# A change to a kernel

A Trainium2 kernel in raw Bass. Each change is traced through the code before it is run; then its result is given, and at the end why.

## The inputs

From the reference program:

~~~python
D_MODEL = 1024
BATCH = 1
SEQ = 256
DEPTH = 2
GRID_W = 64
CTX_LEN = 256
N_MIXERS = 2
HEAD_DIM = 64
NORM_EPS = 1e-6
ATTN_SCALE = HEAD_DIM ** -0.5
A_HEADS = 16
A_KV_HEADS = 4
A_GROUP = A_HEADS // A_KV_HEADS
A_WIDTH = A_HEADS * HEAD_DIM
A_KV_WIDTH = A_KV_HEADS * HEAD_DIM
A_IN = 2 * A_WIDTH + 2 * A_KV_WIDTH
ROPE_THETA = 10000.0
ROPE_AXIS_DIM = HEAD_DIM // 2
ROPE_HALF = ROPE_AXIS_DIM // 2
Q_BLOCK = 128
B_HEADS = 16
B_WIDTH = B_HEADS * HEAD_DIM
B_IN = 4 * B_WIDTH
WIN_R = 8
WIN_C = 16
N_A_LAYERS = (DEPTH + N_MIXERS - 1) // N_MIXERS
N_B_LAYERS = DEPTH // N_MIXERS
N_HEADS = 16
HEAD_DIM_2 = D_MODEL // N_HEADS
MOBA_BLOCK = 256
MOBA_TOPK = 3
N_BUCKETS = 32
MAX_DISTANCE = 128
D_FF = 2816
N_EXPERTS = 8
TOP_K = 2
D_FF_EXPERT = 3584
N_DENSE = (DEPTH + 1) // 2
N_MOE = DEPTH // 2
RMS_EPS = 1e-6
NEG_BIG = -1e30
_drawn_inputs = setup_inputs
def setup_inputs(seed=0):
    out = dict(first_inputs(seed))
    for name, value in second_inputs(seed + 1).items():
        if name != "x":
            out[name + "_2"] = value
    return out
def setup_inputs(seed=0):
    import zlib
    import numpy as np
    out = dict(_drawn_inputs(seed))
    spreads = {}
    factors = {'norm_g': 8.0,
     'a_q_norm_g': 4.456,
     'a_k_norm_g': 8.0,
     'b_rpb': 34.095,
     'final_norm_2': 7.937}
    for name, (base, spread) in spreads.items():
        noise = np.random.default_rng([zlib.crc32(name.encode()), seed]).standard_normal(out[name].shape)
        drawn = base * np.exp(spread * noise) if base else spread * noise
        out[name] = __import__('jax').numpy.asarray(drawn.astype(out[name].dtype))
    for name, factor in factors.items():
        out[name] = (out[name] * factor).astype(out[name].dtype)
    return out
~~~

## The kernel

This version passes the check below. Parts that the changes do not touch are left out, as marked.

~~~python
from contextlib import ExitStack
import numpy as np
import concourse.bass as bass
from concourse import mybir
ALU = mybir.AluOpType
ACT = mybir.ActivationFunctionType
AX = mybir.AxisListType
F32 = mybir.dt.float32
F32R = mybir.dt.float32r
I32 = mybir.dt.int32
U32 = mybir.dt.uint32
P = 128
D = 1024
CH = D // P
TOK = 256
TT = TOK // P
HEADS, HD = 16, 64
PAIRS = HEADS // 2
KVH = 4
GRID_W = 64
GROWS = TOK // GRID_W
RPB_R, RPB_C = 15, 31
# ... lines 23 to 28 left out
MODS = [(0, (0, 2)), (0, (1, 3)), (0, (4, 5)), (1, (0, 2)), (1, (1, 3)), (1, (4, 5))]
NEG = -1e30
EPS = 1e-6
T5W = 384
HF = FF // 256
# ... lines 34 to 41 stand in the diff
    inv = f(10000.0) ** (-np.arange(0, 32, 2, dtype=f) / f(32))
    ang = np.stack([(tok // GRID_W).astype(f)[:, None] * inv, (tok % GRID_W).astype(f)[:, None] * inv], 1)
# ... lines 44 to 62 left out
def build(nc, A, out):
    scratch = nc.dram_tensor("t5_rows", [HEADS, T5W], F32, kind="Internal").ap()
# ... lines 65 to 70 left out
    units, at, unit_at = [], {}, {}
# ... lines 72 to 74 left out
        rows, cols = slice(half * 512, half * 512 + 512), slice(cb * 512, cb * 512 + 512)
        units.append((w[rows, cols].rearrange("(c p) n -> p c n", p=P), 4))
    def columns(name, w, blocks):
        for cb in blocks:
# ... lines 79 to 85 left out
        l, blocks = MODS[q]
# ... lines 87 to 89 left out
        for cb in range(w.shape[1] // 512):
# ... lines 91 to 106 left out
        at[name] = len(units)
        for half in range(2):
# ... lines 109 to 132 left out
    blocks_of = {"a_in": [4] * 5, "a_out": [4] * 2, "b_in": [4] * 8, "b_out": [2] * 2, "qkv0": [4, 4, 2, 4, 4, 2],
                 "o0": [2] * 2, "qkv1": [4, 4, 2, 4, 4, 2], "o1": [2] * 2}
    group_engine, group_at = [], {}
# ... lines 136 to 140 left out
    def beyond(m, n):
        return whole_units[min(splits_before(m + 1) + n, len(whole_units)) - 1] + 1
    for name in ("mod0", "a_in", "a_out", "b_in", "b_out", "qkv0", "o0", "ff", "qkv1", "o1"):
        group_at[name] = len(group_engine)
        def mod_used(q, *which):
            l, blocks = MODS[q]
# ... lines 147 to 150 left out
        if name == "mod0":
            single = mod_used(0, 0, 1)
# ... lines 153 to 160 stand in the diff
            continue
        if name in ("o0", "o1"):
            for cb, n in enumerate(blocks_of[name]):
# ... lines 164 to 168 left out
        for pos, n in enumerate(blocks_of[name]):
            cb = QKV_ORDER[pos] if name in ("qkv0", "qkv1") else pos
# ... lines 171 to 177 stand in the diff
                single += mod_used(*mods_between[name, pos])
            if (name, pos) in mods_after:
                single += mod_used(*mods_after[name, pos])
    last_unit = {k: unit_at[k, len(v) - 1, 1] for k, v in blocks_of.items()}
    last_unit["ff"] = ff_at[2, HF - 1]
    filled = {"s": ("qkv0", "o0"), "m": ("qkv1", "o1")}
# ... lines 184 to 186 left out
    def fill(st, j, part=None):
        name = filled[st][0]
        if not 0 <= j < len(PIECES):
            return []
        steps = [(name, pos, half, i) for pos in (2, 3, 4, 5) for half in range(2) for i in range(blocks_of[name][pos])]
        first = sum(sum(c) for c in PIECES[:j])
        if part is None:
            return steps[first:first + sum(PIECES[j])]
        first += sum(PIECES[j][:part])
        return steps[first:first + PIECES[j][part]]
    def pairs_at(j, part=None):
        parts = OUT_PAIRS.get(j, ([], [], []))
        return parts[part] if part is not None else parts[0] + parts[1] + parts[2]
    def step_unit(name, pos, half):
        return unit_at[name, QKV_ORDER[pos] if name in ("qkv0", "qkv1") else pos, half]
# ... lines 202 to 215 left out
    def emptied_by(g):
        return group_engine[g], group_engine[:g + 1].count(group_engine[g])
    top = ExitStack()
    with top:
        semaphores = {}
        def sem(name):
            if name not in semaphores:
                semaphores[name] = top.enter_context(nc.semaphore(name))
            return semaphores[name]
        def sb(name, shape, dt=F32, ctx=top):
            return ctx.enter_context(nc.sbuf_tensor(name, shape, dt))
        bank = [top.enter_context(nc.psum_tensor(f"bank{i}", [P, 512], F32)) for i in range(8)]
        xs = sb("xs", [P, 2 * TT, D])
# ... lines 229 to 231 left out
        negstrict = ident[:, K_NEGS:K_END]
# ... lines 233 to 242 stand in the diff
        router_w = sb("router_w", [P, CH, EXP])
# ... lines 244 to 251 left out
        h_hi = sb("h_hi", [P, CH, 2 * TOK], F32R, ahead)
        h_lo = sb("h_lo", [P, CH, 2 * TOK], F32R, ahead)
        prob = sb("prob", [P, 3, 512], F32, ahead)
        prob_t = sb("prob_t", [P, 2, 512], F32, ahead)
        work = sb("work", [P, 4, 512], F32, ahead)
# ... lines 257 to 286 left out
        q_2 = sb("q_2", [P, PAIRS, TOK], F32, lay_2)
        k_2 = sb("k_2", [P, PAIRS, TOK], F32, lay_2)
        v_2 = sb("v_2", [P, TT, D], F32, lay_2)
# ... lines 290 to 293 left out
        hid_s = sb("hid_s", [P, 2, 512], F32, lay_2)
        hid_f = sb("hid_f", [P, 2, 512], F32, lay_2)
# ... lines 296 to 351 left out
        def x_done_in(name, t=TT - 1):
            return emptied["dve"], emptied_by(group_at[name] + sum(blocks_of[name]) - 1)[1] - (TT - 1 - t)
        def wait_used(eng, m):
            name, n = used_by[m]
            eng.wait_ge(sem(name), n)
# ... lines 357 to 381 left out
        product = sem("group_product_ready")
        emptied = {"act": sem("bank_emptied_act"), "dve": sem("bank_emptied_dve")}
# ... lines 384 to 414 left out
        def value_operand(st, h, chunk):
            if st == "a":
                return v_a[:, chunk, h // 4 * HD:h // 4 * HD + HD]
# ... lines 418 to 428 stand in the diff
            signals[role] = {st: len(plans[st]) for st in "absm"}
        for role in ("gated", "out_hi", "out_lo"):
            signals[role] = {st: plans[st][-1][2] + 1 for st in "absm"}
        stage_sem = {role: sem(role) for role in signals}
        def reached(st, role, n):
            stages = list(signals[role])
            return stage_sem[role], sum(signals[role][s] for s in stages[:stages.index(st)]) + n
# ... lines 436 to 463 left out
            return bank[7 if q else 3]
# ... lines 465 to 470 stand in the diff
        def group_starts(st):
# ... lines 472 to 527 left out
                    sp.wait_ge(sem("f1_x_done"), 2)
# ... lines 529 to 558 left out
        def _(act):
            state = {"split": 0}
            def load(dst, src, name, n=16):
                act.dma_start(dst, src).then_inc(sem(name), n)
            vec = work[:, 0, 0:P]
            rows = [(V_C, A["c"].rearrange("l (c p) -> (l c) p", p=P)),
                    (V_C + CH, A["c_ctx"].rearrange("(c p) -> c p", p=P)),
# ... lines 566 to 572 stand in the diff
            load(spread, A["spread"], "spread_landed")
            load(work[:, 1, 0:4 * HD], A["once"], "constants_landed")
            load(work[0:BUCKETS, 2, 0:T5W], A["onehot"], "t5_landed")
# ... lines 576 to 578 left out
            def split(upto):
                while state["split"] < min(upto, NS):
                    m = state["split"]
                    state["split"] += 1
                    if m not in whole_units:
                        continue
                    act.wait_ge(*raw_landed(m))
                    if splits_before(m) >= NSPLIT:
                        wait_used(act, whole_units[splits_before(m) - NSPLIT])
                    nc.scalar.activation(w_hi[:, split_slot(m), :], raw_unit(m), ACT.Copy).then_inc(hi_ready, 1)
# ... lines 589 to 608 left out
            def norm_squares(st, tiles, x_done):
                for t in range(tiles):
# ... lines 611 to 613 left out
                    nc.scalar.activation(prob[:, 1:3, :].rearrange("p a n -> p (a n)"), xs[:, t, :], ACT.Square,
                                         accum_out=stat[:, t:t + 1]).then_inc(stage_sem["squares"], 1)
            def norm(st, tiles, x_done, read_before, midway=None):
                if x_done:
                    norm_squares(st, tiles, x_done)
                if read_before is not None:
                    wait_used(act, read_before)
                l = {"n0": 0, "n1": 1}.get(st)
                for c in range(CH):
                    if midway and c == CH // 2:
                        midway()
                    if l is not None and c % 2:
                        act.wait_ge(*reached(st, "transposed", c + 1))
                        act.wait_ge(sem("gain_ready"), 2 * l + c // 4 + 1)
                        if c >= 2:
                            act.wait_ge(*reached(st, "h_lo", c - 1))
                        for w in range(tiles // TT):
                            cols = slice(w * TOK, (w + 1) * TOK)
                            last = nc.scalar.activation(work[:, c % 2, cols], bank[4 + c % 4][:, cols], ACT.Identity,
                                                        bias=mod[:, l, c, w:w + 1], scale=gain[:, l, c, w:w + 1])
                        last.then_inc(sem("h_full_odd"), 1)
                        act.wait_ge(sem("h_full_odd"), CH // 2 * l + c // 2 + 1)
# ... lines 636 to 641 stand in the diff
                act.wait_ge(product, g + 1)
                evac(cb, i, bank[g % 4]).then_inc(emptied["act"], 1)
            def linear(name, blocks, evac, after=None):
                for pos in range(blocks):
                    split(beyond(step_unit(name, pos, 1), 2))
                    for i in range(blocks_of[name][pos]):
                        evacuate(name, pos, i, evac)
                    if after:
                        after(pos)
            def attention_by_two(st):
                plan = plans[st]
                ends, n = group_ends(st), len(plan)
                for j in range(n // 2 + 6):
# ... lines 655 to 673 left out
                    if u in ends:
                        p = ends[u]
                        act.wait_ge(*reached(st, "gated", p + 1))
                        nc.scalar.activation(attended(0, st, p), gated_half(p), ACT.Copy).then_inc(stage_sem["out_hi"], 1)
            def attention_filled(st, evac):
                if st == "s":
# ... lines 680 to 686 stand in the diff
                    evacuate_part(j - 1, 2)
# ... lines 688 to 721 left out
                            nc.scalar.activation(weight_slot(i), weight_slot(i), ACT.Exp).then_inc(stage_sem["prob"], 1)
                    split(units_by(st, j))
            norm_squares("n0", 4, lambda t: (sem("x_landed"), 32))
# ... lines 725 to 761 left out
            norm_squares("n1", 4, lambda t: (sem("a_x_done"), 5 + t))
            split(beyond(last_unit["a_out"], 2))
            norm("n1", 4, None, last_unit["a_out"])
            def flipped(b):
                return b[:, 0:TOK].rearrange("p (t n) -> p t n", t=TT)[:, :, ::-1]
            def evac_b(cb, i, b):
# ... lines 768 to 775 left out
                return nc.scalar.activation(z_b[:, c, :], b[:, 0:TOK], ACT.Silu)
            linear("b_in", 8, evac_b, lambda cb: mods("b_in", cb))
# ... lines 778 to 823 stand in the diff
                    act.wait_ge(*x_done(t))
                    if t:
                        act.wait_ge(*reached(st, "squares", t))
                    nc.scalar.activation(scratch(t), xs[:, t, :], ACT.Square, accum_out=stat[:, t:t + 1]).then_inc(stage_sem["squares"], 1)
# ... lines 828 to 891 left out
        def _(dve):
            state = {"split": 0}
            last_count = {}
            def then(ins, name):
                last_count[name] = last_count.get(name, 0) + 1
                ins.then_inc(sem(name), 1)
                dve.wait_ge(sem(name), last_count[name])
            def split(upto):
                while state["split"] < min(upto, NS):
                    m = state["split"]
                    state["split"] += 1
                    if m not in whole_units:
                        continue
                    dve.wait_ge(hi_ready, splits_before(m + 1))
                    nc.vector.tensor_tensor(w_lo[:, split_slot(m), :], raw_unit(m),
                                            w_hi[:, split_slot(m), :].bitcast(F32), ALU.subtract).then_inc(lo_ready, 1)
                while state["split"] < NS and state["split"] not in whole_units:
                    state["split"] += 1
# ... lines 910 to 956 left out
            def roots(st, tiles):
                dve.wait_ge(*reached(st, "squares", tiles))
                v, r = stat[:, 4:4 + tiles], stat[:, 8:8 + tiles]
                nc.vector.tensor_scalar(v, stat[:, 0:tiles], 1.0 / D, EPS, ALU.mult, ALU.add).then_inc(stage_sem["mean"], 1)
                dve.wait_ge(*reached(st, "root", 1))
                return r
            def norm_diag(st, tiles):
# ... lines 964 to 969 stand in the diff
                if read_before is not None:
                    wait_used(dve, read_before)
                width = tiles * P
                shared = shift is not None
                def rest(c):
                    dve.wait_ge(*reached(st, "h_hi", c + 1))
# ... lines 976 to 978 left out
                                            h_hi[:, c, 0:width].bitcast(F32), ALU.subtract).then_inc(stage_sem["h_lo"], 1)
                for c in range(CH):
# ... lines 981 to 989 left out
                    for w in range(tiles // TT):
                        cols = slice(w * TOK, (w + 1) * TOK)
# ... lines 992 to 997 left out
                    last.then_inc(stage_sem["h_full"], 1)
# ... lines 999 to 1012 left out
            def attention_by_two(st, gate, read_before):
# ... lines 1014 to 1016 left out
                for j in range(n // 2 + 7):
# ... lines 1018 to 1042 left out
                            last.then_inc(stage_sem["prob"], 1)
                    u = 2 * (j - 6) + 1
                    if u in ends:
# ... lines 1046 to 1048 left out
                        nc.vector.tensor_tensor(attended(1, st, p), gated_half(p), attended(0, st, p).bitcast(F32), ALU.subtract)\
                          .then_inc(stage_sem["out_lo"], 1)
                    u = 2 * (j - 4) + 1
                    if u in ends:
                        p = ends[u]
                        dve.wait_ge(*reached(st, "mixed", u + 1))
                        if p >= 2:
                            dve.wait_ge(*reached(st, "out_hi", p - 1))
# ... lines 1057 to 1062 stand in the diff
                    if raw_free_at is not None and earlier < raw_free_at <= state["split"]:
                        dve.wait_ge(lo_ready, splits_before(raw_free_at))
                        for _ in range(4):
                            dve.nop().then_inc(x_raw_free, 1)
# ... lines 1067 to 1072 stand in the diff
                            dve.wait_ge(*reached(st, "out_hi", p - 1))
                            dve.wait_ge(*reached(st, "out_lo", p - 1))
                        gate(p, bank[O_BANK[st][0]][:, 0:TOK], gated_half(p)).then_inc(stage_sem["gated"], 1)
# ... lines 1076 to 1114 left out
                    if st == "m" and units_now:
# ... lines 1116 to 1119 left out
                        for i in units_now:
                            for g, (t, q0, k0, nk, c0) in enumerate(segs):
# ... lines 1122 to 1127 stand in the diff
                for cb in range(2):
                    split(at[name] + 4 if name in ("o0", "o1") else beyond(unit_at[name, cb, 1], 1 if (name, cb) == ("a_out", 1) else 2))
                    cols = slice(cb * 512, (cb + 1) * 512)
                    for t in range(tiles):
                        g = g0 + cb * tiles + t
                        dve.wait_ge(product, g + 1)
# ... lines 1134 to 1137 left out
                        if gates:
                            tmp = work[:, g % 2, :]
                            if g - g0 >= 2:
                                dve.wait_ge(sem(st + "_x_done"), g - g0 - 1)
                            ins = nc.vector.tensor_tensor(tmp, bank[g % 4][:], gate_b[:, gates(t), cols], ALU.mult)
                            ins.then_inc(emptied["dve"], 1)
                            dve.wait_ge(emptied["dve"], emptied_by(g)[1])
                            ins = nc.vector.tensor_tensor(x, x, tmp, ALU.add)
                        else:
                            ins = nc.vector.tensor_tensor(x, x, bank[g % 4][:], ALU.add)
# ... lines 1148 to 1153 stand in the diff
            def second_half():
                split(unit_at["a_in", 0, 1] + 1)
# ... lines 1156 to 1159 left out
            for cb in range(5):
# ... lines 1161 to 1169 left out
                for tt in range(4):
                    j = 4 * cb + tt
                    sq, qn = prob_t[:, 0, 0:w], work[:, 0, 0:w]
                    src = prob[:, j % 3, 0:w]
# ... lines 1174 to 1227 left out
            dve.wait_ge(emptied["act"], emptied_by(group_at["b_in"] + 31)[1])
            attention_by_two("b", gate_bx, last_unit["b_in"])
# ... lines 1230 to 1261 stand in the diff
                nc.vector.tensor_tensor(hid_lo[:, j % 2, :], hid_f[:, j % 2, :], hid_hi[:, j % 2, :].bitcast(F32), ALU.subtract)\
# ... lines 1263 to 1280 stand in the diff
            attention_filled("m", unflip_copy, NS - 1)
# ... lines 1282 to 1393 left out
            def visit(v, last):
# ... lines 1395 to 1397 left out
                for n, kind, j, half in visit_steps(last):
# ... lines 1399 to 1417 left out
                    if kind == 2 and j == NJ - 1:
                        dve.wait_ge(sem("y_hi_ready"), v * 2 + half + 1)
                        cols = slice(half * 512, (half + 1) * 512)
# ... lines 1421 to 1437 left out
        @block.gpsimd
# ... lines 1439 to 1445 stand in the diff
            for j in range(12):
                heads = 8 if j < 8 else 4
# ... lines 1448 to 1450 left out
            for w in range(2):
                pool.dma_start(gate_b[:, w, :], bass.AP(A["b_mod"].tensor, 2 * D, [[0, P], [1, D]])).then_inc(sem("gate_bias_landed"), 16)
            pool.wait_ge(sem("a_x_done"), 8)
            pool.dma_start(gate_b[:, 0, :], bass.AP(A["b_mod"].tensor, 5 * D, [[0, P], [1, D]])).then_inc(sem("gate_bias_1_landed"), 16)
            pool.dma_start(gate_b[:, 1, :], bass.AP(A["final_norm_g"].tensor, 0, [[0, P], [1, D]]))\
                .then_inc(sem("final_gain_landed"), 16)
# ... lines 1457 to 1467 left out
            pool.wait_ge(sem("f1_x_done"), 2)
            pool.dma_start(gate_b[:, 0, :], bass.AP(A["ffn_norm_2"].tensor, D, [[0, P], [1, D]])).then_inc(sem("ffn_gain_landed"), 16)
# ... lines 1470 to 1490 left out
        def _(pe):
            def three(out_, a_hi, a_lo, b_hi, b_lo, start, stop):
# ... lines 1493 to 1499 stand in the diff
            nc.tensor.matmul(bank[7][0:HEADS, 0:T5W], work[0:BUCKETS, 3, 0:HEADS], work[0:BUCKETS, 2, 0:T5W],
                             start=True, stop=True).then_inc(sem("t5_rows"), 1)
            def mod_unit(q, s, half):
                l, blocks = MODS[q]
# ... lines 1504 to 1529 left out
            def norm_chunks(st, tiles, chunks):
                for c in chunks:
# ... lines 1532 to 1538 left out
                    last.then_inc(stage_sem["transposed"], 1)
            def norm(st, tiles):
# ... lines 1541 to 1546 stand in the diff
                    pe.wait_ge(lo_ready, splits_before(m + 1))
# ... lines 1548 to 1551 left out
                if half == 0 and g >= 4:
                    pe.wait_ge(emptied[emptied_by(g - 4)[0]], emptied_by(g - 4)[1])
                b = bank[g % 4]
                for c in range(4):
# ... lines 1556 to 1559 left out
                    if form[0] == "rows":
                        cols = slice(form[1] * P, (form[1] + 1) * P)
                        ins = three(b[:], h_hi[:, k, cols], h_lo[:, k, cols], hi[:, c, :], lo[:, c, :], first_, last_)
                    else:
                        cols = slice(form[1] * P, (form[1] + 1) * P)
# ... lines 1565 to 1570 left out
            def linear(name, blocks, forms, after=None, st=None, between=None, begin=0):
                for cb in range(begin, blocks):
                    for half in range(2):
                        for i, f in enumerate(forms(cb)):
                            half_group(name, cb, half, i, f, reached(st, "h_lo", CH) if st and cb == 0 and half else None)
                            if between:
                                between(cb, half, i)
                    if after:
                        after(cb)
# ... lines 1580 to 1582 left out
            def qkv_form(pos, i):
                return ("rows", i) if pos in (2, 5) else ("cols", i, TOK)
            def out_pair(st, p, cb):
# ... lines 1586 to 1592 stand in the diff
                pe.wait_ge(*reached(st, "out_lo", p + 1))
# ... lines 1594 to 1602 left out
            def attention_by_two(st):
                plan = plans[st]
                starts, n = group_starts(st), len(plan)
                for j in range(n // 2 + 4):
# ... lines 1607 to 1627 left out
                    if 0 <= v < n:
# ... lines 1629 to 1635 left out
                        for t, chunk, c, first, end in pieces:
                            for u in (v, v + 1):
# ... lines 1638 to 1640 left out
                                if (t, chunk, c, first, end) == pieces[-1]:
                                    last.then_inc(stage_sem["mixed"], 1)
                pe.wait_ge(*reached(st, "out_lo", max(group_ends(st).values()) + 1))
            def attention_filled(st):
# ... lines 1645 to 1651 stand in the diff
                    for p, cb in pairs_at(j, part):
                        out_pair(st, p, cb)
                def turn(u):
                    pe.wait_ge(*reached(st, "prob", u + 1))
                    if u:
                        pe.wait_ge(*reached(st, "prob_t", u))
                    source = weight_slot(u) if st == "s" else prob_slot(u)
                    for c in range(T5W // P):
                        last = nc.tensor.transpose(bank[T_BANK[st][0]][:, c * P:(c + 1) * P], source[:, c * P:(c + 1) * P], eye)
                    last.then_inc(stage_sem["prob_turned"], 1)
# ... lines 1662 to 1756 left out
            pe.wait_ge(emptied["act"], emptied_by(group_at["b_in"] + 31)[1])
            pe.wait_ge(sem("mod_row_ready"), 6)
            attention_by_two("b")
# ... lines 1760 to 1778 stand in the diff
                            ins = three(bank[4 + 2 * t + half][:], hid_hi[:, j % 2, tok], hid_lo[:, j % 2, tok], hi[:, c, n], lo[:, c, n],
                                        j == 0 and c == 0, j == HF - 1 and c == 1)
                        if j == HF - 1 and (t, half) != (1, 1):
                            ins.then_inc(sem("ff_out_ready"), 1)
                ins.then_inc(w_used, 1)
            for j in range(HF):
                for kind in (1, 3):
# ... lines 1786 to 1788 left out
                    who, n = emptied_by(g - 4)
                    pe.wait_ge(emptied[who], n)
# ... lines 1791 to 1807 stand in the diff
            for i in range(6):
# ... lines 1809 to 1874 left out
                def turn(j):
                    pe.wait_ge(sem("act_f_ready"), v * NJ + j + 1)
                    for c in range(4):
                        ins = nc.tensor.transpose(bank[2][:, c * P:(c + 1) * P], act_f[:, c * P:(c + 1) * P], eye)
                    ins.then_inc(sem("x_turned"), 1)
# ... lines 1880 to 1926 left out
    A = {k: nc.dram_tensor("in_" + k, a.shape, mybir.dt.from_np(a.dtype), kind="ExternalInput").ap() for k, a in arrays.items()}
# ... lines 1928 to 1931 left out
~~~

## The check

Each version is built for the chip and then run in the instruction-level simulator with its race detector on. The run must end, and the outputs must be finite and agree with the reference within bounds. A version can fail by a data race, a semaphore race, a deadlock, NaN or inf, wrong values, a read of memory that it has not written, or a refusal by the build. The simulator fills memory that was never written with NaN and refuses most reads of bytes that still belong to an earlier tile.

## Change 1, to the kernel above

~~~diff
--- before.py
+++ after.py
@@ -34,8 +34,8 @@
 BIAS_RING = 8
 MAXOVER = 3
 QKV_ORDER = [0, 2, 4, 1, 3, 5]
-V_NORM, V_BMOD, V_MIX, V_FFN, V_C = 0, 16, 64, 80, 96
-NVEC = 112
+V_NORM, V_BMOD, V_MIX, V_FFN, V_C, V_FINAL = 0, 16, 64, 80, 96, 112
+NVEC = 120
 def shape_constants():
     f = np.float32
     tok = np.arange(TOK)
@@ -153,8 +153,8 @@
             continue
         if name == "ff":
             for j in range(HF):
-                for kind, who in ((1, "act"), (3, "dve")):
-                    group_engine.append(who)
+                for kind in (1, 3):
+                    group_engine.append("dve")
                     used_by[ff_at[kind, j]] = ("group_product_ready", len(group_engine))
                 single += 1
                 used_by[ff_at[2, j]] = ("w_used", single)
@@ -171,7 +171,7 @@
             if (name, pos) == ("a_in", 0):
                 single += mod_used(*mods_between[name, pos])
             single += 1
-            group_engine += ["dve" if name[1:] in ("_out", "0", "1") else "act"] * n
+            group_engine += ["dve" if name[1:] in ("_out", "0", "1") or name[:3] == "qkv" and cb < 4 else "act"] * n
             used_by[unit_at[name, cb, 0]] = ("w_used", single)
             used_by[unit_at[name, cb, 1]] = ("group_product_ready", len(group_engine))
             if (name, pos) == ("a_out", 1):
@@ -233,10 +233,12 @@
         eye = ident[:, 0:P]
         vec_t = sb("vec_t", [P, NVEC])
         ones = sb("ones", [P, TOK])
+        mix_gain = sb("mix_gain", [P, CH])
         stat = sb("stat", [P, 16])
         qk_root = sb("qk_root", [P, 8])
         minus_half = sb("minus_half", [P, 8])
         diag = sb("diag", [P, 2 * TT, P])
+        root_row = diag[:, TT:2 * TT, :].rearrange("p t n -> p (t n)")
         gate_b = sb("gate_b", [P, 2, D])
         route = sb("route", [P, 2 * P])
         spread = route[:, 0:4]
@@ -418,11 +420,14 @@
             return (v_b if st == "b" else v_2)[:, chunk, h * HD:h * HD + HD]
         norm_tiles = {"n0": 4, "n1": 4, "f1": 2, "n2": 2, "n3": 2, "n4": 2, "n5": 2, "n6": 2}
         whole = ("n0", "n1", "n2", "n3", "n4")
+        rooted_late = ("n2", "n3", "n4")
         signals = {"squares": norm_tiles, "mean": {st: 1 for st in norm_tiles}, "root": {st: 1 for st in norm_tiles},
                    "diag": {st: norm_tiles[st] for st in whole}}
         for role in ("transposed", "h_full", "h_hi", "h_lo"):
             signals[role] = {st: CH for st in whole}
-        signals["h_full"].update(n0=CH // 2, n1=CH // 2)
+        signals["h_full"] = {"n0": CH // 2, "n1": CH // 2}
+        for role in ("root_spread", "root_kept"):
+            signals[role] = {st: 1 for st in rooted_late}
         for role in ("negmax", "exp"):
             signals[role] = {st: len(plans[st]) for st in "abm"}
         for role in ("scores", "prob", "prob_turned", "prob_t", "mixed"):
@@ -465,6 +470,20 @@
         def mod_row_of(q):
             return gate_row if MODS[q][1] == (4, 5) else mod_row
         rows_turned = [q for q in range(len(MODS)) if MODS[q][1] != (4, 5)]
+        def late_gain(st, c):
+            return {"n2": mix_gain[:, c:c + 1], "n3": vec_t[:, V_FFN + c:V_FFN + c + 1],
+                    "n4": vec_t[:, V_MIX + CH + c:V_MIX + CH + c + 1]}[st]
+        def late_turned(c):
+            return bank[(4, 6, 5, 7)[c // 2]][:, c % 2 * TOK:(c % 2 + 1) * TOK]
+        def late_root(st):
+            return stat[:, 12:14] if st == "n2" else stat[:, 8:10]
+        def late_x(st, cb):
+            if st == "n2":
+                return sem("b_x_done"), TT * (cb + 1)
+            if st == "n4":
+                return sem("ff_x_done"), TT * (cb + 1)
+            name = {"n3": "o0"}[st]
+            return emptied["dve"], emptied_by(group_at[name] + TT * (cb + 1) - 1)[1]
         def group_ends(st):
             u = plans[st]
             return {i: u[i][2] for i in range(len(u)) if i + 1 == len(u) or u[i + 1][2] != u[i][2]}
@@ -566,7 +585,8 @@
                     (V_NORM, A["norm_g"].rearrange("l (c p) -> (l c) p", p=P)),
                     (V_BMOD, A["b_mod"].rearrange("l (c p) -> (l c) p", p=P)),
                     (V_MIX, A["mixer_norm_2"].rearrange("l (c p) -> (l c) p", p=P)),
-                    (V_FFN, A["ffn_norm_2"].rearrange("l (c p) -> (l c) p", p=P))]
+                    (V_FFN, A["ffn_norm_2"].rearrange("l (c p) -> (l c) p", p=P)),
+                    (V_FINAL, A["final_norm_g"].rearrange("(c p) -> c p", p=P))]
             for r0, src in rows:
                 load(vec[r0:r0 + src.shape[0], :], src, "vectors_landed")
             load(ident[:], A["keep"], "constants_landed")
@@ -636,6 +656,20 @@
                     else:
                         act.wait_ge(*reached(st, "h_full", c // 2 + 1 if l is not None else c + 1))
                     nc.scalar.activation(h_hi[:, c, 0:tiles * P], work[:, c % 2, 0:tiles * P], ACT.Copy).then_inc(stage_sem["h_hi"], 1)
+            def late_norm(st, read_before):
+                if read_before is not None:
+                    wait_used(act, read_before)
+                if st == "n2":
+                    act.wait_ge(sem("mix_gain_ready"), 1)
+                for c in range(CH):
+                    act.wait_ge(*reached(st, "transposed", c + 1))
+                    nc.scalar.activation(h_hi[:, c, 0:TOK], late_turned(c), ACT.Copy, scale=late_gain(st, c)).then_inc(stage_sem["h_hi"], 1)
+            def row_squares(st, src, x_done, sums):
+                for t in range(TT):
+                    act.wait_ge(*x_done)
+                    act.wait_ge(*reached(st, "squares", t))
+                    nc.scalar.activation(prob[:, 1:3, :].rearrange("p a n -> p (a n)"), src(t), ACT.Square,
+                                         accum_out=stat[:, sums + t:sums + t + 1]).then_inc(stage_sem["squares"], 1)
             def evacuate(name, pos, i, evac):
                 cb = QKV_ORDER[pos] if name in ("qkv0", "qkv1") else pos
                 g = group_at[name] + sum(blocks_of[name][:pos]) + i
@@ -680,7 +714,7 @@
                     nc.scalar.preload_act_table_set("natural_log_exp_and_others")
                 def evacuate_part(j, part):
                     for name, pos, half, i in fill(st, j, part):
-                        if half:
+                        if half and QKV_ORDER[pos] >= 4:
                             evacuate(name, pos, i, evac)
                 for j in range(PAIRS + 3):
                     units_now = (2 * j, 2 * j + 1) if j < PAIRS else ()
@@ -778,46 +812,39 @@
             attention_by_two("b")
             split(at["b_out"] + 4)
             split(at["qkv0"] + 2)
-            for t in range(TT):
-                act.wait_ge(sem("b_x_done"), 3 + t)
-                if t:
-                    act.wait_ge(*reached("f1", "squares", t))
-                nc.scalar.activation(prob[:, 0:2, :].rearrange("p a n -> p (a n)"), xs[:, t, :], ACT.Square,
-                                     accum_out=stat[:, t:t + 1]).then_inc(stage_sem["squares"], 1)
-            def evac_qkv(flip):
+            late_norm("n2", last_unit["b_out"])
+            row_squares("f1", lambda t: xs[:, t, :], late_x("n2", 1), 0)
+            row_squares("n2", lambda t: work[:, 2 * t:2 * t + 2, :].rearrange("p a n -> p (a n)"), (sem("f1_gained"), 2), 2)
+            def evac_v(st):
                 def evac(cb, i, b):
-                    c = cb % 2 * 4 + i
-                    if cb < 2:
-                        src = flipped(b) if flip else b[:, 0:TOK].rearrange("p (t n) -> p t n", t=TT)
-                        return nc.scalar.activation(q_2[:, c, :].rearrange("p (t n) -> p t n", t=TT), src,
-                                                    ACT.Copy, scale=HD ** -0.5)
-                    if cb < 4:
-                        return nc.scalar.activation(k_2[:, c, :], b[:, 0:TOK], ACT.Copy)
-                    return nc.scalar.activation(v_2[:, i, (cb - 4) * 512:(cb - 3) * 512], b[:], ACT.Copy)
+                    act.wait_ge(*reached(st, "diag", TT))
+                    return nc.scalar.activation(v_2[:, i, (cb - 4) * 512:(cb - 3) * 512], b[:], ACT.Copy, scale=late_root(st)[:, i:i + 1])
                 return evac
-            norm("n2", 2, lambda t: (sem("f1_x_done"), 1 + t), last_unit["b_out"])
-            linear("qkv0", 2, evac_qkv(False))
-            attention_filled("s", evac_qkv(False))
+            def linear_qk(name):
+                for pos in range(2):
+                    split(beyond(step_unit(name, pos, 1), 2))
+            linear_qk("qkv0")
+            attention_filled("s", evac_v("n2"))
             split(at["o0"] + 4)
             split(at["ff"] + 2)
-            norm("n3", 2, lambda t: x_done_in("o0", t), last_unit["o0"])
+            late_norm("n3", None)
+            row_squares("n3", lambda t: xs[:, t, :], late_x("n3", 1), 0)
             g0 = group_at["ff"]
             for j in range(HF):
                 split(ff_at[1, j] + 3)
-                act.wait_ge(product, g0 + 2 * j + 1)
-                if j >= 2:
-                    act.wait_ge(emptied["dve"], emptied_by(g0 + 2 * j - 3)[1])
-                nc.scalar.activation(hid_s[:, j % 2, :], bank[(g0 + 2 * j) % 4][:], ACT.Silu).then_inc(emptied["act"], 1)
+                act.wait_ge(emptied["dve"], emptied_by(g0 + 2 * j)[1])
+                nc.scalar.activation(hid_s[:, j % 2, :], hid_s[:, j % 2, :], ACT.Silu).then_inc(sem("ff_silu"), 1)
                 split(ff_at[3, j] + 3)
-                act.wait_ge(emptied["dve"], emptied_by(g0 + 2 * j + 1)[1])
+                act.wait_ge(sem("ff_hid"), j + 1)
                 if j >= 2:
                     wait_used(act, ff_at[2, j - 2])
                 nc.scalar.activation(hid_hi[:, j % 2, :], hid_f[:, j % 2, :], ACT.Copy).then_inc(sem("ff_hid_hi"), 1)
                 split(ff_at[1, min(j + 1, HF - 1)] + 2)
             split(at["qkv1"] + 2)
-            norm("n4", 2, lambda t: (sem("ff_x_done"), 2 * t + 2), last_unit["ff"])
-            linear("qkv1", 2, evac_qkv(True))
-            attention_filled("m", evac_qkv(True))
+            late_norm("n4", None)
+            row_squares("n4", lambda t: xs[:, t, :], late_x("n4", 1), 0)
+            linear_qk("qkv1")
+            attention_filled("m", evac_v("n4"))
             split(NS)
             def squares(st, tiles, x_done, scratch):
                 for t in range(tiles):
@@ -964,6 +991,30 @@
                 r = roots(st, tiles)
                 for t in range(tiles):
                     nc.vector.tensor_scalar(diag[:, t, :], eye, r[:, t:t + 1], None, ALU.mult).then_inc(stage_sem["diag"], 1)
+            def late_norm(st):
+                for c in range(CH):
+                    dve.wait_ge(*reached(st, "h_hi", c + 1))
+                    nc.vector.scalar_tensor_tensor(h_lo[:, c, 0:TOK], late_turned(c), late_gain(st, c), h_hi[:, c, 0:TOK].bitcast(F32),
+                                                   ALU.mult, ALU.subtract).then_inc(stage_sem["h_lo"], 1)
+            def late_diag(st):
+                for t in range(TT):
+                    nc.vector.tensor_scalar(diag[:, t, :], eye, late_root(st)[:, t:t + 1], None, ALU.mult).then_inc(stage_sem["diag"], 1)
+            def keep_root(st):
+                dve.wait_ge(*reached(st, "root_spread", 1))
+                nc.vector.tensor_copy(root_row, bank[4][:, 0:TOK]).then_inc(stage_sem["root_kept"], 1)
+                dve.wait_ge(*reached(st, "root_kept", 1))
+            def evacuate_qk(name, pos, i, flip):
+                cb = QKV_ORDER[pos]
+                g = group_at[name] + sum(blocks_of[name][:pos]) + i
+                dve.wait_ge(product, g + 1)
+                b, c = bank[g % 4][:, 0:TOK], cb % 2 * 4 + i
+                by_tile = lambda ap: ap.rearrange("p (t n) -> p t n", t=TT)
+                if cb >= 2:
+                    ins = nc.vector.tensor_tensor(k_2[:, c, :], b, root_row, ALU.mult)
+                else:
+                    turn = (lambda ap: by_tile(ap)[:, :, ::-1]) if flip else by_tile
+                    ins = nc.vector.scalar_tensor_tensor(by_tile(q_2[:, c, :]), turn(b), HD ** -0.5, turn(root_row), ALU.mult, ALU.mult)
+                ins.then_inc(emptied["dve"], 1)
             def norm(st, tiles, scale, shift, read_before, midway=None, early=None):
                 if st != "n0":
                     norm_diag(st, tiles)
@@ -1057,6 +1108,10 @@
                             dve.wait_ge(*reached(st, "out_lo", p - 1))
                         gate(p, mixed_home(p), gated_half(p)).then_inc(stage_sem["gated"], 1)
             def attention_filled(st, gate, raw_free_at=None):
+                def evacuate_part(j, part):
+                    for name, pos, half, i in fill(st, j, part):
+                        if half and QKV_ORDER[pos] < 4:
+                            evacuate_qk(name, pos, i, st == "m")
                 def split_more(upto):
                     earlier = state["split"]
                     split(upto)
@@ -1067,6 +1122,7 @@
                 for j in range(PAIRS + 3):
                     units_now = (2 * j, 2 * j + 1) if j < PAIRS else ()
                     p = j - 2
+                    evacuate_part(j - 1, 2)
                     if 0 <= p < PAIRS:
                         dve.wait_ge(*reached(st, "mixed", 2 * p + 2))
                         if p >= 2:
@@ -1122,6 +1178,8 @@
                                 pr = prob_slot(i)[:, c0:c0 + nk]
                                 last = nc.vector.tensor_scalar(pr, pr, inv[:, i % 4, g:g + 1], None, ALU.mult)
                             last.then_inc(stage_sem["prob"], 1)
+                    evacuate_part(j, 0)
+                    evacuate_part(j, 1)
                     split_more(units_by(st, j))
             def residual(name, st, tiles, gates):
                 g0 = group_at[name]
@@ -1148,6 +1206,8 @@
                             ins.then_inc(emptied["dve"], 1)
                             continue
                         ins.then_inc(sem(st + "_x_done"), 1)
+            nc.vector.tensor_tensor(mix_gain[:], vec_t[:, V_MIX:V_MIX + CH], vec_t[:, V_FINAL:V_FINAL + CH], ALU.mult)\
+              .then_inc(sem("mix_gain_ready"), 1)
             norm_diag("n0", 4)
             add_mod_bias(0)
             gains(0, 0)
@@ -1230,32 +1290,60 @@
             add_gates(4, 6)
             dve.wait_ge(sem("gate_ready"), 6)
             residual("b_out", "b", 2, lambda t: 0)
+            late_norm("n2")
+            dve.wait_ge(sem("final_gain_landed"), 16)
+            gained = lambda t: work[:, 2 * t:2 * t + 2, :].rearrange("p a n -> p (a n)")
+            for t in range(TT):
+                nc.vector.tensor_tensor(gained(t), xs[:, t, :], gate_b[:, 1, :], ALU.mult).then_inc(sem("f1_gained"), 1)
             r = roots("f1", TT)
-            dve.wait_ge(sem("final_gain_landed"), 16)
-            for t in range(TT):
-                nc.vector.scalar_tensor_tensor(xs[:, t, :], xs[:, t, :], r[:, t:t + 1], gate_b[:, 1, :], ALU.mult, ALU.mult)\
-                  .then_inc(sem("f1_x_done"), 1)
-            dve.wait_ge(sem("f1_x_done"), 2)
-            norm("n2", 2, lambda c, w: vec_t[:, V_MIX + c:V_MIX + c + 1], None, last_unit["b_out"])
-            for cb in range(2):
-                split(at["qkv0"] + 2 * cb + 4)
+            dve.wait_ge(*reached("n2", "squares", TT))
+            then(nc.vector.scalar_tensor_tensor(stat[:, 6:8], stat[:, 2:4], 1.0 / D, r, ALU.mult, ALU.mult), "n2_step")
+            then(nc.vector.tensor_tensor(stat[:, 6:8], stat[:, 6:8], r, ALU.mult), "n2_step")
+            nc.vector.tensor_scalar(stat[:, 6:8], stat[:, 6:8], EPS, None, ALU.add).then_inc(stage_sem["mean"], 1)
+            dve.wait_ge(*reached("n2", "root", 1))
+            then(nc.vector.tensor_tensor(late_root("n2"), stat[:, 10:12], r, ALU.mult), "n2_step")
+            late_diag("n2")
+            split(at["qkv0"] + 4)
+            keep_root("n2")
+            for pos in range(2):
+                for i in range(4):
+                    evacuate_qk("qkv0", pos, i, False)
+                if pos == 0:
+                    split(at["qkv0"] + 6)
+                    dve.wait_ge(sem("f1_gained"), 2)
+                    for t in range(TT):
+                        nc.vector.tensor_scalar(xs[:, t, :], gained(t), r[:, t:t + 1], None, ALU.mult).then_inc(sem("f1_x_done"), 1)
             def unturned_copy(p, b, o):
                 return nc.vector.tensor_copy(o, b)
             attention_filled("s", unturned_copy)
+            dve.wait_ge(sem("f1_x_done"), 2)
             residual("o0", "o0", 2, None)
-            norm("n3", 2, lambda c, w: vec_t[:, V_FFN + c:V_FFN + c + 1], None, last_unit["o0"])
+            late_norm("n3")
+            roots("n3", TT)
+            late_diag("n3")
             g0 = group_at["ff"]
+            by_tokens = lambda ap: ap.rearrange("p (a n) -> p a n", a=2)
+            root_twice = root_row.unsqueeze(1).broadcast_to([P, 2, TOK])
             for j in range(HF):
                 split(ff_at[1, j] + 3)
+                if j == 0:
+                    keep_root("n3")
+                dve.wait_ge(product, g0 + 2 * j + 1)
+                if j >= 2:
+                    dve.wait_ge(sem("ff_hid"), j - 1)
+                nc.vector.tensor_tensor(by_tokens(hid_s[:, j % 2, :]), by_tokens(bank[(g0 + 2 * j) % 4][:]), root_twice, ALU.mult)\
+                  .then_inc(emptied["dve"], 1)
                 split(ff_at[3, j] + 3)
                 dve.wait_ge(product, g0 + 2 * j + 2)
-                dve.wait_ge(emptied["act"], emptied_by(g0 + 2 * j)[1])
                 if j >= 2:
                     dve.wait_ge(sem("ff_hid_hi"), j - 1)
                     dve.wait_ge(sem("ff_hid_lo"), j - 1)
-                nc.vector.tensor_tensor(hid_f[:, j % 2, :], hid_s[:, j % 2, :], bank[(g0 + 2 * j + 1) % 4][:], ALU.mult)\
+                nc.vector.tensor_tensor(by_tokens(hid_f[:, j % 2, :]), by_tokens(bank[(g0 + 2 * j + 1) % 4][:]), root_twice, ALU.mult)\
                   .then_inc(emptied["dve"], 1)
                 dve.wait_ge(emptied["dve"], emptied_by(g0 + 2 * j + 1)[1])
+                dve.wait_ge(sem("ff_silu"), j + 1)
+                nc.vector.tensor_tensor(hid_f[:, j % 2, :], hid_s[:, j % 2, :], hid_f[:, j % 2, :], ALU.mult).then_inc(sem("ff_hid"), 1)
+                dve.wait_ge(sem("ff_hid"), j + 1)
                 dve.wait_ge(sem("ff_hid_hi"), j + 1)
                 if j >= 2:
                     wait_used(dve, ff_at[2, j - 2])
@@ -1263,18 +1351,25 @@
                   .then_inc(sem("ff_hid_lo"), 1)
                 split(ff_at[1, min(j + 1, HF - 1)] + 2)
             split(at["qkv1"] + 2)
-            for t in range(TT):
-                for half in range(2):
+            for half in range(2):
+                for t in range(TT):
                     if (t, half) == (1, 1):
                         wait_used(dve, last_unit["ff"])
                     else:
-                        dve.wait_ge(sem("ff_out_ready"), 2 * t + half + 1)
+                        dve.wait_ge(sem("ff_out_ready"), 2 * half + t + 1)
                     x = xs[:, t, half * 512:(half + 1) * 512]
                     nc.vector.tensor_tensor(x, x, bank[4 + 2 * t + half][:], ALU.add).then_inc(sem("ff_x_done"), 1)
             dve.wait_ge(sem("ff_x_done"), 4)
-            norm("n4", 2, lambda c, w: vec_t[:, V_MIX + CH + c:V_MIX + CH + c + 1], None, last_unit["ff"])
-            for cb in range(2):
-                split(at["qkv1"] + 2 * cb + 4)
+            late_norm("n4")
+            roots("n4", TT)
+            late_diag("n4")
+            split(at["qkv1"] + 4)
+            keep_root("n4")
+            for pos in range(2):
+                for i in range(4):
+                    evacuate_qk("qkv1", pos, i, True)
+                if pos == 0:
+                    split(at["qkv1"] + 6)
             def unflip_copy(p, b, o):
                 unflip = lambda ap: ap.rearrange("p (t n) -> p t n", t=TT)
                 return nc.vector.tensor_copy(unflip(o), unflip(b[:, 0:TOK])[:, :, ::-1])
@@ -1439,7 +1534,8 @@
         def _(pool):
             def root(st, tiles):
                 pool.wait_ge(*reached(st, "mean", 1))
-                nc.gpsimd.tensor_tensor(stat[:, 8:8 + tiles], stat[:, 4:4 + tiles], minus_half[:, 0:tiles], ALU.pow)\
+                c = TT if st == "n2" else 0
+                nc.gpsimd.tensor_tensor(stat[:, 8 + c:8 + c + tiles], stat[:, 4 + c:4 + c + tiles], minus_half[:, 0:tiles], ALU.pow)\
                   .then_inc(stage_sem["root"], 1)
             pool.wait_ge(sem("ones_ready"), 2)
             root("n0", 4)
@@ -1493,7 +1589,7 @@
                 nc.tensor.matmul(out_, a_hi, b_hi, start=start, stop=False)
                 nc.tensor.matmul(out_, a_hi, b_lo, start=False, stop=False)
                 return nc.tensor.matmul(out_, a_lo, b_hi, start=False, stop=stop)
-            pe.wait_ge(sem("vectors_landed"), 96)
+            pe.wait_ge(sem("vectors_landed"), 112)
             pe.wait_ge(sem("constants_landed"), 32)
             nc.tensor.transpose(bank[6][:, 0:NVEC], work[0:NVEC, 0, 0:P], eye[0:NVEC, 0:NVEC]).then_inc(sem("vec_turned"), 1)
             pe.wait_ge(sem("t5_landed"), 32)
@@ -1541,6 +1637,26 @@
                 pe.wait_ge(*reached(st, "diag", tiles))
                 norm_chunks(st, tiles, range(CH))
                 pe.wait_ge(*reached(st, "h_lo", CH // 2))
+            def late_norm(st):
+                for c in range(CH):
+                    if c % 4 == 0:
+                        pe.wait_ge(*late_x(st, c // 4))
+                    for t in range(TT):
+                        last = nc.tensor.transpose(late_turned(c)[:, t * P:(t + 1) * P], xs[:, t, c * P:(c + 1) * P], eye)
+                    last.then_inc(stage_sem["transposed"], 1)
+            def spread_root(st):
+                pe.wait_ge(*reached(st, "diag", TT))
+                pe.wait_ge(*reached(st, "h_lo", CH))
+                for t in range(TT):
+                    last = nc.tensor.matmul(bank[4][:, t * P:(t + 1) * P], ones[:, 0:P], diag[:, t, :], start=True, stop=True)
+                last.then_inc(stage_sem["root_spread"], 1)
+            def late_linear(name, st, spread_at):
+                for pos in range(2):
+                    for half in range(2):
+                        for i in range(4):
+                            half_group(name, pos, half, i, ("cols", i, TOK), None, st if pos == 0 and i == 0 else None)
+                            if (pos, half, i) == spread_at:
+                                spread_root(st)
             def half_group(name, pos, half, i, form, first=None, by_chunk=None):
                 m = step_unit(name, pos, half)
                 if i == 0:
@@ -1586,7 +1702,8 @@
                 name = filled[st][1]
                 g0, half = group_at[name], p // 4
                 if p + cb == 0:
-                    pe.wait_ge(emptied["act"], emptied_by(g0 - 1)[1])
+                    for g in (g0 - 1, group_at[filled[st][0]] + sum(blocks_of[filled[st][0]][:5]) - 1):
+                        pe.wait_ge(emptied[emptied_by(g)[0]], emptied_by(g)[1])
                 m = unit_at[name, cb, half]
                 if p % 4 == 0:
                     pe.wait_ge(lo_ready, splits_before(m + 1))
@@ -1645,7 +1762,8 @@
                 name = filled[st][0]
                 g0 = group_at[name]
                 def evacuated(blocks):
-                    return emptied["act"], emptied_by(g0 + sum(blocks_of[name][:blocks]) - 1)[1]
+                    who, n = emptied_by(g0 + sum(blocks_of[name][:blocks]) - 1)
+                    return emptied[who], n
                 def pieces(j, part):
                     for piece in fill(st, j, part):
                         half_group(*piece, qkv_form(piece[1], piece[3]))
@@ -1760,19 +1878,19 @@
             spread_gates(0, 4)
             linear("b_out", 2, lambda cb: rows(2))
             pe.wait_ge(sem("gate_ready"), 6)
-            norm("n2", 2)
-            linear("qkv0", 2, lambda pos: cols(TOK), None, "n2")
+            late_norm("n2")
+            late_linear("qkv0", "n2", (0, 1, 2))
             pe.wait_ge(sem("future_ready"), 1)
             attention_filled("s")
-            norm("n3", 2)
+            late_norm("n3")
             g0 = group_at["ff"]
             def ff_out(j):
                 m = ff_at[2, j]
                 pe.wait_ge(lo_ready, splits_before(m + 1))
                 pe.wait_ge(sem("ff_hid_lo"), j + 1)
                 hi, lo = unit_view(w_hi, m, 2), unit_view(w_lo, m, 2)
-                for t in range(TT):
-                    for half in range(2):
+                for half in range(2):
+                    for t in range(TT):
                         for c in range(2):
                             tok = slice(c * TOK + t * P, c * TOK + (t + 1) * P)
                             n = slice(half * 512, (half + 1) * 512)
@@ -1791,17 +1909,19 @@
                     hi, lo = unit_view(w_hi, m, 8), unit_view(w_lo, m, 8)
                     for i in range(2):
                         for c in range(CH):
-                            if g == g0 and c == CH // 2:
-                                pe.wait_ge(*reached("n3", "h_lo", CH))
+                            if g == g0 and i == 0:
+                                pe.wait_ge(*reached("n3", "h_lo", c + 1))
                             f = slice(i * P, (i + 1) * P)
                             ins = three(bank[g % 4][:, i * TOK:(i + 1) * TOK], hi[:, c, f], lo[:, c, f], h_hi[:, c, 0:TOK], h_lo[:, c, 0:TOK],
                                         c == 0, c == CH - 1)
                     ins.then_inc(product, 1)
+                    if g == g0:
+                        spread_root("n3")
                 if j:
                     ff_out(j - 1)
             ff_out(HF - 1)
-            norm("n4", 2)
-            linear("qkv1", 2, lambda pos: cols(TOK), None, "n4")
+            late_norm("n4")
+            late_linear("qkv1", "n4", (0, 1, 0))
             attention_filled("m")
             pe.wait_ge(product, len(group_engine))
             pe.wait_ge(*x_done_in("o1"))
~~~

### Trace

1. The diff in order.
- Constants: `V_FINAL` = 112, `NVEC` = 120.
- `group_engine`: both ff groups of each j go to DVE, as do the q and k groups (`cb < 4`).
- New `mix_gain` [P, 8]; `root_row` is `diag[:, 2:4]`.
- `signals`: `h_full` keeps n0 and n1; `root_spread` and `root_kept` are added for n2 to n4.
- Helpers `late_gain`, `late_turned` (banks 4, 6, 5, 7, two chunks each), `late_root`, `late_x`.
- A seventh row load on `vectors_landed`.
- ACT: `late_norm`, `row_squares`, `evac_v`; ff Silu in place on `hid_s`.
- DVE: `late_norm`, `late_diag`, `keep_root`, `evacuate_qk`, `mix_gain`, a new f1/n2 sequence, new ff evacuation, half-outer residual.
- Pool: `root` uses column offset 2 for n2.
- PE: wait of 112, `late_norm`, `spread_root`, `late_linear`, two waits in `out_pair`, half-outer `ff_out`.

2. Vectors. Rows are c, c_ctx, norm, b_mod, mix, ffn, final: 7 × 16 = 112, which matches `pe.wait_ge(sem("vectors_landed"), 112)`. Final takes rows 112..119, below 128. The transpose of `work[0:NVEC, 0, 0:P]` fills 120 columns of bank 6, inside 512.

`mix_gain` reads `vec_t` on DVE just before `norm_diag("n0", 4)`. The write of `vec_t` and its wait are in lines left out; later helpers on that queue read the same tensor.

3. Arithmetic for n2. Should the late root equal r1·r2? `h` holds xs·mixer·final. `stat[:, 2:4]` sums (xs·final)²; two products with `r` and 1/D give its mean times r1², then EPS is added. Pool raises `stat[:, 6:8]` into `stat[:, 10:12]`, and `stat[:, 12:14]` = that × `r`. That is r1·r2. Columns end at 13 of 16. Each DVE step here whose result the next DVE step reads goes through `then`, which waits, as the Trainium skill requires for a same-engine read after write.

4. n2 on PE. `b_x_done` is 2 after column block 0 (two tiles), 4 after block 1; `late_x` gives 2 and 4, so chunks 0..3 read columns 0..511 that are final. ACT's h_hi write first takes `wait_used(act, last_unit["b_out"])`. DVE's h_lo write waits for h_hi c + 1. `spread_root` overwrites bank 4 only after h_lo 8, so no reader of `late_turned` remains.

Chunk 7 is at bank 7, columns 256..511. A ones-matrix times diag puts r[n] on every partition; the second `start=True` clears bits, not data, so the first 128 columns survive.

5. Same-bank access. PE may transpose chunk 1 into bank 4 columns 256..511 while ACT reads columns 0..255, since ACT waits only for transposed 1 and nothing holds PE back. ACT on chunk 1 may also meet DVE on chunk 0. The bytes are disjoint, so there is no overlapping-address race, but the Trainium skill's PSUM page calls for ordering by bank × quadrant, disjoint columns included. This suspicion stays open: it turns on whether the race detector counts banks or bytes.

6. qkv0 without deadlock? PE issues pos 0 half 0 i 0..3, half 1 i 0..2, then the spread. These use four banks and need no evacuation of their own. DVE reaches `keep_root` after `split(at["qkv0"] + 4)`, whose w_hi parts come from ACT's `linear_qk`. ACT is held before that by `f1_gained`, which DVE raises earlier. Then eight evacuations free banks for pos 1.

7. f1 writes. `xs` is overwritten after pos 0. Its readers were the transposes (closed through root_spread), ACT's f1 squares (closed through `roots("f1", TT)`), and DVE's own gained products (`f1_gained` 2). The o0 residual waits for `f1_x_done` 2.

8. `f1_x_done` now comes after the n2 root. SP and Pool both wait for 2 of it: `sp.wait_ge(sem("f1_x_done"), 2)` and Pool before the ffn gain DMA. If Pool called `root("n2", ...)` behind that wait, DVE and Pool would wait on each other; likewise if SP held back a unit below qkv0 + 6. The call sites and the SP condition are in lines left out, so neither cycle can be shown.

9. Attention fills. DVE evacuates pos 3 and 4, ACT pos 2 and 5, each in group order, so the counts of `emptied_by` hold. `out_pair` waits for the last k group and the last v group; together these cover the four banks reused by o0. `evac_v` waits for diag 2, which follows the `late_root` write. Whether a piece asks for a bank emptied later in the same turn depends on `PIECES`, left out.

10. n3 and ff. `late_norm("n3", None)` has no used-wait, but ACT waits for transposed, and matmuls complete in program order, so older readers of h_hi are done.

For j = 0, DVE keeps the root, scales bank g0, and ACT applies Silu after that emptied count. DVE scales the second bank, waits `ff_silu` 1, multiplies, and raises `ff_hid` 1; ACT then writes hid_hi. For j = 2, `hid_s` reuse waits `ff_hid` 1, and `hid_f` waits hi and lo 1. At j = 10 the pattern is unchanged.

`ff_out(0)` writes bank 4 only after `ff_hid_lo` 1, which follows `keep_root("n3")`.

11. n4. PE order (half 0: banks 4, 6; half 1: banks 5, 7) gives ready 1, 2, 3, then w_used; DVE's `2 * half + t + 1` gives the same. `ff_x_done` 2 frees banks 4 and 6 for chunks 0..3, and 4 frees 5 and 7. The flipped q reverses both the bank view and `root_row`, so tokens stay matched.

12. Operands. Each `scalar_tensor_tensor` has one PSUM input and one SBUF input, and outputs go to SBUF. The pool operands are in `stat`, SBUF. `diag[:, 2:4]` was last needed by n1.

13. Weighing. Every value and every printed wait agrees. What remains is unproved: the moved `f1_x_done` against unseen Pool and SP order, and shared banks with disjoint columns. The riskiest new access is the spread into bank 4, closed by `pe.wait_ge(*reached(st, "h_lo", CH))`. The forecast is a pass, with real doubt about a hang or a bank conflict.

Verdict before the run: it passes the check (chance of passing: 57 in 100).

### Result

The version failed with a data race.

~~~text
PsumBankConflict: PSUM bank conflict (core 0): Activation READ(bank4) and the earlier PE WRITE(bank4) both use PSUM bank 4, partitions 0-31, and nothing orders them: the earlier instruction is PE instruction #2508 and engine Activation is only synchronized with PE instructions through #2506.
Prior Instruction I-9108 :  PE Matmult out=[dt.float32@bank4_set+384:[[512, 128], [1, 128]]] in=[dt.float32@ident_set:[[448, 128], [1, 128]], dt.float32@xs_set+1152:[[4096, 128], [1, 128]]] start_tensor_calc=True stop_tensor_calc=True is_transpose=True tile_size=(128, 128) tile_position=(0, 0)  update:S[transposed]++1
Current Instruction I-2036 : ACT Activation wait:S[transposed]>=17 out=[dt.float32r@h_hi_set:[[4096, 128], [1, 256]]] in=[dt.float32@bank4_set:[[512, 128], [1, 256]], 0, dt.float32@mix_gain_set:[[8, 128], [1, 1]], 0] func=ActivationFunctionType.Copy  update:S[h_hi]++1
~~~

## Trying a fix

Step 5 found this. `transposed` >= 17 is 8 + 8 + chunk 0 of n2, PE #2506; the write at bank 4 + 384 from `xs` + 1152 is chunk 1's second transpose, #2508. ACT and DVE then share the bank likewise, for n2 to n4; each reader needs both chunks handed over.

~~~diff
--- before.py
+++ after.py
@@ -663,5 +663,5 @@
                     act.wait_ge(sem("mix_gain_ready"), 1)
                 for c in range(CH):
-                    act.wait_ge(*reached(st, "transposed", c + 1))
+                    act.wait_ge(*reached(st, "transposed", c // 2 * 2 + 2))
                     nc.scalar.activation(h_hi[:, c, 0:TOK], late_turned(c), ACT.Copy, scale=late_gain(st, c)).then_inc(stage_sem["h_hi"], 1)
             def row_squares(st, src, x_done, sums):
@@ -994,5 +994,5 @@
             def late_norm(st):
                 for c in range(CH):
-                    dve.wait_ge(*reached(st, "h_hi", c + 1))
+                    dve.wait_ge(*reached(st, "h_hi", c // 2 * 2 + 2))
                     nc.vector.scalar_tensor_tensor(h_lo[:, c, 0:TOK], late_turned(c), late_gain(st, c), h_hi[:, c, 0:TOK].bitcast(F32),
                                                    ALU.mult, ALU.subtract).then_inc(stage_sem["h_lo"], 1)
~~~

Each bank now passes from PE to ACT to DVE only when both of its chunks are done. The counts become 2, 2, 4, 4, up to 8, and no pair crosses the column block of `late_x`; PE waits for neither reader while it transposes, so no cycle is added. The doubt is a second fault hidden by the first: the later `f1_x_done` may hold Pool or SP in lines left out. Chance of passing: 70 in 100.

The patched version passed the check.

The pass confirms the pairwise handover in the simulator; the patched version was not run on a chip. It cures the fault and keeps the change's layout: the waits order the engines on each bank. Given up are ACT's read of an even chunk beside PE's transpose of the odd one, and DVE's beside ACT's. The ACT hunk was not run alone, so no message shows the conflict between ACT and DVE; the DVE hunk rests on the printed waits and the bank rule. The pass also settles the hang that the forecast feared from `f1_x_done`.

## Why change 1 failed

Ownership of PSUM goes by bank × quadrant, disjoint columns included, as the Trainium skill's PSUM page has it. Before the change ACT took `h_hi` from `work`, an SBUF copy, and the printed PSUM reads of that norm go to `bank[4 + c % 4]`, where adjacent chunks lie in different banks.

A chip would be harmed when the two overlap: that page reports the collision error and mostly wrong data for colliding reads. Not run there.

The trace in hindsight. Step 5 reached the very pair and cited the bank × quadrant rule, then left the matter open on whether the detector "counts banks or bytes". The message answers that it counts banks, and the cited PSUM page had already settled it for the chip: collisions were measured with disjoint columns of one bank, TensorE write against ScalarE read among the pairings.

Step 13 then said "every printed wait agrees" and forecast a pass; it still listed shared banks as unproved, but step 5 had shown that the needed wait is missing. It also named the spread into bank 4 as the riskiest access, although that one is guarded by `h_lo` CH.

Step 12 is wrong in a detail: the first `n2_step` `scalar_tensor_tensor` reads only `stat`, with no PSUM input, and Pool's `root` also reads `minus_half`, which is in SBUF too. Step 6 miscounts: the four evacuations of pos 0, not eight, free the banks for pos 1, since the other four empty pos 1 itself. The hang left open in step 8 is not borne out: the patched version keeps those lines and ends in the simulator.

To carry over. When a change packs two chunks into the halves of one PSUM bank, check that the TensorE write of the second is ordered after the other engines' reads of the first, or before them; disjoint columns do not separate them. Check two reading engines against each other in the same way.
